# A change to a kernel

A Trainium2 kernel in Tile. Each change is traced through the code before it is run; then its result is given, and at the end why.

## The inputs

From the reference program:

~~~python
D_MODEL = 1024
BATCH = 1
SEQ = 512
DEPTH = 2
GRID_W = 64
CTX_LEN = 256
D_FF = ((8 * D_MODEL // 3 + 255) // 256) * 256
HALF_STEP = 0.5
N_MOD = 9
RMS_EPS = 1e-6
NEG_INF = -1e30
CONV_CH = D_MODEL // 4
CONV_K = 3
POOL_CH = D_MODEL // 4
POOL_WINDOWS = (2, 4, 8, 16)
POOL_GROUP = POOL_CH // 4
NA_HEAD_DIM = 64
NA_CH = D_MODEL // 2
NA_HEADS = NA_CH // NA_HEAD_DIM
NA_KH_MAX = 8
NA_KW = 16
NA_QC = 16
NA_KB = NA_QC + NA_KW - 1
D_MIX = CONV_CH + POOL_CH + NA_CH
OFF_B = CONV_CH
OFF_C = 2 * CONV_CH
OFF_P = 3 * CONV_CH
OFF_Q = 3 * CONV_CH + POOL_CH
OFF_K = OFF_Q + NA_CH
OFF_V = OFF_K + NA_CH
D_IN = OFF_V + NA_CH
kernel_name = 'hybrid_conv_pool_neighbourhood_macaron_dit'
_drawn_inputs = setup_inputs
def setup_inputs(seed: int = 0) -> dict:
    key = jax.random.key(seed)
    ks = jax.random.split(key, 16)
    f32 = jnp.float32
    nrm = lambda k, shape, s: jax.random.normal(k, shape, f32) * s
    return {
        'x': nrm(ks[0], (BATCH, SEQ, D_MODEL), 1.0),
        'c': nrm(ks[1], (BATCH, D_MODEL), 1.0),
        'ctx': nrm(ks[2], (BATCH, CTX_LEN, D_MODEL), 1.0),
        'c_ctx': nrm(ks[3], (D_MODEL,), 1.0),
        'w_mod': nrm(ks[4], (DEPTH, D_MODEL, N_MOD * D_MODEL), 0.5 * D_MODEL ** -0.5),
        'b_mod': nrm(ks[5], (DEPTH, N_MOD * D_MODEL), 0.01),
        'norm_g': 1.0 + nrm(ks[6], (DEPTH, 3, D_MODEL), 0.02),
        'ffn_w_in': nrm(ks[7], (DEPTH, 2, D_MODEL, 2 * D_FF), D_MODEL ** -0.5),
        'ffn_w_out': nrm(ks[8], (DEPTH, 2, D_FF, D_MODEL), D_FF ** -0.5),
        'w_in': nrm(ks[9], (DEPTH, D_MODEL, D_IN), D_MODEL ** -0.5),
        'conv_w': nrm(ks[10], (DEPTH, CONV_K, CONV_CH), CONV_K ** -0.5),
        'pool_w': nrm(ks[11], (DEPTH, len(POOL_WINDOWS), POOL_GROUP, POOL_GROUP), POOL_GROUP ** -0.5),
        'pool_scale': 1.0 + nrm(ks[12], (DEPTH, POOL_CH), 0.1),
        'rpb': nrm(ks[13], (DEPTH, NA_HEADS, 2 * NA_KH_MAX - 1, 2 * NA_KW - 1), 0.1),
        'w_out': nrm(ks[14], (DEPTH, D_MIX, D_MODEL), D_MIX ** -0.5),
        'final_g': 1.0 + nrm(ks[15], (D_MODEL,), 0.02),
    }
def setup_inputs(seed=0):
    import zlib
    import numpy as np
    out = dict(_drawn_inputs(seed))
    spreads = {}
    factors = {'b_mod': 3.664, 'norm_g': 4.777, 'pool_scale': 10.053, 'rpb': 55.624, 'final_g': 8.216}
    for name, (base, spread) in spreads.items():
        noise = np.random.default_rng([zlib.crc32(name.encode()), seed]).standard_normal(out[name].shape)
        drawn = base * np.exp(spread * noise) if base else spread * noise
        out[name] = __import__('jax').numpy.asarray(drawn.astype(out[name].dtype))
    for name, factor in factors.items():
        out[name] = (out[name] * factor).astype(out[name].dtype)
    return out
~~~

## The kernel

This version passes the check below. Parts that the changes do not touch are left out, as marked.

~~~python
import heapq
import numpy as np
import concourse.bass as bass
from concourse import mybir
F32 = mybir.dt.float32
F32R = mybir.dt.float32r
AF = mybir.ActivationFunctionType
OP = mybir.AluOpType
AX = mybir.AxisListType
PSUM = bass.MemoryType.PSUM
DRAM = bass.MemoryType.DRAM
P = 128
D = 1024
KT = 8
NX = 512
NCTX = 256
T = NX + NCTX
NF = 22
DEPTH = 2
EPS = 1e-6
CHUNKS = [[0, 1]] + [list(range(2 + 4 * i, 6 + 4 * i)) for i in range(5)]
UNIT = 1024
FFN_UNITS = 66
MIX_UNITS = 20
LAYER_UNITS = 2 * FFN_UNITS + MIX_UNITS + 8
MIX_TILES = [None, 8, 12, 4, 0, 9, 13, 2, 6, None, 10, 14, 5, 1, 11, 15, 3, 7]
X, C = (0, 512, 0), (512, 256, 1)
XA, XB = (0, 256, 0), (256, 256, 0)
C_C, C_B, C_G, C_FG, C_CW, C_PS, C_PW = 0, 16, 160, 208, 216, 228, 232
NPAR = 232 + 512
K_ID, K_MASK, K_INV, K_EDGE = 0, 128, 224, 226
NCONST = 226 + 32
def flat(ap):
    return ap.rearrange("p a c -> p (a c)")
class Builder:
    NSTG, NHL, NG, NWM = 3, 6, 6, 3
    def __init__(self, tc, nc, ins, out):
        self.tc, self.nc, self.ins, self.out = tc, nc, ins, out
        self.cnt = 0
        self.t = self.base = 0.0
        self.events = []
        self.busy = False
        self.ready = set()
        self.sqs = {}
        self.sq_rest = None
        self.mod_done = set()
    def nm(self, s):
        self.cnt += 1
        return f"{s}_{self.cnt}"
    def bank(self):
        return self.psum.tile([P, 512], F32, tag="b", name=self.nm("b"))
    def tmp(self):
        return self.work.tile([P, 512], F32, tag="tmp", name=self.nm("tmp"))
    def small(self, n):
        return self.pers.tile([P, n], F32, tag="small", bufs=16, name=self.nm("sm"))
    def mixt(self, shape, tag, bufs, dt=F32):
        return self.mix.tile(shape, dt, tag=tag, bufs=bufs, name=self.nm(tag))
    def defer(self, us, fn, tag=None):
        self.cnt += 1
        heapq.heappush(self.events, (max(self.t, self.base) + us, self.cnt, tag, fn))
    def take(self, e):
        self.busy, busy = True, self.busy
        self.base, base = e[0], self.base
        e[3]()
        self.base, self.busy = base, busy
    def adv(self, cols):
        self.t += cols / 2400.0
        while not self.busy and self.events and self.events[0][0] <= self.t:
            self.take(heapq.heappop(self.events))
    def flush(self, until, *tags):
        while not until():
            e = min(x for x in self.events if x[2] in tags)
            self.events.remove(e)
            heapq.heapify(self.events)
            self.take(e)
    def flush_tag(self, tag, *more):
        self.flush(lambda: all(e[2] != tag for e in self.events), tag, *more)
    def flush_all(self):
        while self.events:
            self.take(heapq.heappop(self.events))
    def init_stream(self):
        order = []
        for l in range(DEPTH):
            b = l * LAYER_UNITS
            order += range(b, b + FFN_UNITS + MIX_UNITS)
            wo = list(range(b + FFN_UNITS + MIX_UNITS, b + FFN_UNITS + MIX_UNITS + 8))
            order += wo + wo
            order += range(b + FFN_UNITS + MIX_UNITS + 8, b + LAYER_UNITS)
        self.order = order
        self.w_dma = self.w_split = self.w_used = self.w_base = 0
        self.stg, self.hl, self.w_low = {}, {}, {}
    def w_load(self, upto):
        while self.w_dma < min(upto, len(self.order)):
            t = self.pers.tile([P, UNIT], F32, tag="stg", bufs=self.NSTG, name=self.nm("stg"))
            self.nc.sync.dma_start(t, self.ins["w"][self.order[self.w_dma]])
            self.stg[self.w_dma] = t
            self.w_dma += 1
    def w_prep(self, upto):
        while self.w_split < min(upto, len(self.order)):
            u = self.w_split
            self.w_load(u + 1)
            t = self.pers.tile([P, 2, 8, P], F32R, tag="hl", bufs=self.NHL, name=self.nm("hl"))
            self.nc.scalar.copy(flat(t[:, 0]), self.stg[u])
            self.hl[u] = self.w_low[u] = t
            self.w_split += 1
            self.defer(1.2, lambda u=u: self.w_rest(u), "low")
    def w_rest(self, u):
        if u in self.w_low:
            t = self.w_low.pop(u)
            self.nc.vector.tensor_tensor(flat(t[:, 1]), self.stg.pop(u), flat(t[:, 0]).bitcast(F32), OP.subtract)
            self.defer(1.0, lambda: self.w_load(u + 1 + self.NSTG), "load")
    def w_next(self, more=False):
        if not more:
            self.w_base = self.w_used
        u = self.w_used
        self.w_prep(max(self.w_base + self.NHL - 1, u + 1))
        for i in sorted(self.w_low):
            if i <= u:
                self.w_rest(i)
        self.w_used += 1
        return self.hl.pop(u)
    def w_free(self):
        self.w_base += 1
        self.w_prep(self.w_base + self.NHL - 1)
    def mm(self, w, b, xs, first, last):
        mm = self.nc.tensor.matmul
        whi, wlo = w[:, 0, b, :], w[:, 1, b, :]
        for o, hi, lo in xs:
            mm(o, whi, hi, start=first, stop=False)
            mm(o, whi, lo, start=False, stop=False)
        for o, hi, lo in xs:
            mm(o, wlo, hi, start=False, stop=last)
        self.adv(3 * sum(x[1].shape[-1] for x in xs))
    def mm3(self, o, a, b, first=True, last=True):
        mm = self.nc.tensor.matmul
        mm(o, a[0], b[0], start=first, stop=False)
        mm(o, a[0], b[1], start=False, stop=False)
        mm(o, a[1], b[0], start=False, stop=last)
        n = 1
        for d in b[0].shape[1:]:
            n *= d
        self.adv(3 * n)
    def transposes(self, ps, srcs):
        for i, a in enumerate(srcs):
            self.nc.tensor.transpose(ps[:, i * P:(i + 1) * P], a, self.ident)
        self.adv(260 * len(srcs))
    def split(self, hi, lo, src, wait=1.0, tag="split", after=None):
        self.nc.scalar.copy(hi, src)
        def low():
            self.nc.vector.tensor_tensor(lo, src, hi.bitcast(F32), OP.subtract)
            if after is not None:
                after()
        self.defer(wait, low, tag)
    def mod_put(self, l, c0, n, v, src):
        nc = self.nc
        dst = self.M[l][:, v, c0:c0 + n]
        b = C_B + l * 72 + c0
        slot = c0 // 8
        nc.vector.tensor_tensor(dst, src, self.par[:, b:b + n], OP.add)
        if slot % 3 == 1:
            g = C_G + (l * 3 + slot // 3) * 8 + c0 % 8
            nc.vector.scalar_tensor_tensor(out=dst, in0=dst, scalar=1.0, in1=self.par[:, g:g + n], op0=OP.add, op1=OP.mult)
        elif slot in (2, 8):
            nc.vector.tensor_scalar(dst, dst, 0.5, None, OP.mult)
        self.mod_done.add((l, c0))
    def mod_add(self, acc, k, src):
        for v in range(2):
            sc = self.sc[:, 2 * k + v: 2 * k + v + 1]
            if k == 0:
                self.nc.vector.tensor_scalar(acc[:, v], src, sc, None, OP.mult)
            else:
                self.nc.vector.scalar_tensor_tensor(out=acc[:, v], in0=src, scalar=sc, in1=acc[:, v], op0=OP.mult, op1=OP.add)
    def mod_fold(self, l, c0, n, acc):
        for v in range(2):
            ps = self.bank()
            self.transposes(ps, [acc[:, v, b * P:(b + 1) * P] for b in range(n)])
            r = self.small(4)[:, :n]
            self.nc.vector.tensor_reduce(r, ps[:, :n * P].rearrange("p (b c) -> p b c", b=n), axis=AX.X, op=OP.add)
            self.mod_put(l, c0, n, v, r)
    def mod_acc(self, n):
        return self.wm_pool.tile([P, 2, n * P], F32, tag="acc", bufs=1, name=self.nm("acc"))
    def mod_chain(self, blocks):
        if not blocks:
            return
        l, cb = blocks[0]
        ts = []
        for kh in range(2):
            t = self.wm_pool.tile([P, 4, 512], F32, tag="wm", bufs=self.NWM, name=self.nm("wm"))
            self.nc.sync.dma_start(t, self.ins["wm"][l, cb, kh])
            ts.append(t)
        acc = []
        def step(k):
            if k == 0:
                acc.append(self.mod_acc(4))
            self.mod_add(acc[0], k, ts[k // 4][:, k % 4, :])
            if k < KT - 1:
                self.defer(self.mod_step, lambda: step(k + 1), "mod")
            else:
                self.defer(3.0, fold, "mod")
        def fold():
            self.mod_fold(l, cb * 4, 4, acc[0])
            self.mod_chain(blocks[1:])
        self.defer(8.0, lambda: step(0), "mod")
    def mcol(self, l, v, slot, k):
        self.flush(lambda: any((l, slot * 8 + k - j) in self.mod_done for j in range(k % 4 + 1)), "mod")
        return self.M[l][:, v, slot * 8 + k: slot * 8 + k + 1]
    def sq_add(self, st, k):
        nc = self.nc
        c0, n, _ = st
        xs = self.x[k][:, c0:c0 + n]
        if k == 0:
            a = self.sqs[st] = self.work.tile([P, 512], F32, tag="sqs", bufs=2, name=self.nm("sqs"))
            nc.scalar.activation(a[:, :n], xs, AF.Square)
            return
        a = self.sqs[st]
        sq = self.tmp()
        nc.scalar.activation(sq[:, :n], xs, AF.Square)
        self.sq_flush()
        self.sq_rest = lambda: nc.vector.tensor_tensor(a[:, :n], a[:, :n], sq[:, :n], OP.add)
    def sq_flush(self):
        if self.sq_rest is not None:
            self.sq_rest()
            self.sq_rest = None
    def rstd(self, st):
        nc = self.nc
        nb = st[1] // P
        self.sq_flush()
        a = self.sqs.pop(st)
        ps = self.bank()
        self.transposes(ps, [a[:, b * P:(b + 1) * P] for b in range(nb)])
        ms, r, t = (self.small(4)[:, :nb] for _ in range(3))
        nc.vector.tensor_reduce(ms, ps[:, :nb * P].rearrange("p (b c) -> p b c", b=nb), axis=AX.X, op=OP.add)
        nc.vector.tensor_scalar(ms, ms, 1.0 / D, EPS, OP.mult, OP.add)
        nc.scalar.activation(t, ms, AF.Sqrt)
        nc.vector.reciprocal(r, t)
        nc.vector.tensor_tensor(t, r, r, OP.mult)
        nc.vector.tensor_tensor(t, t, ms, OP.mult)
        nc.vector.tensor_scalar(t, t, -0.5, 1.5, OP.mult, OP.add)
        nc.vector.tensor_tensor(r, r, t, OP.mult)
        return r
    def spread(self, st, r):
        bc = self.bank()
        self.transposes(bc, [r[:, b:b + 1].broadcast_to([P, P]) for b in range(st[1] // P)])
        return bc
    def norm_tile(self, l, i, st, bc, k):
        nc = self.nc
        c0, n, v = st
        a, sh = self.mcol(l, v, 3 * i + 1, k), self.mcol(l, v, 3 * i, k)
        t, hf = self.tmp()[:, :n], self.tmp()[:, :n]
        hi, lo = self.hhi[k][:, c0:c0 + n], self.hlo[k][:, c0:c0 + n]
        nc.vector.tensor_tensor(t, self.x[k][:, c0:c0 + n], bc[:, :n], OP.mult)
        nc.scalar.activation(hi, t, AF.Identity, bias=sh, scale=a)
        nc.gpsimd.tensor_scalar(hf, t, a, sh, OP.mult, OP.add)
        def rest():
            nc.vector.tensor_tensor(lo, hf, hi.bitcast(F32), OP.subtract)
            self.ready.add((st, k))
        return rest
    def with_rstd(self, st, then, wait):
        tag = ("norm", st)
        def first():
            r = self.rstd(st)
            self.defer(2.3, lambda: then(self.spread(st, r)), tag)
        self.defer(wait, first, tag)
    def norm(self, l, i, st, wait):
        self.ready -= {(st, k) for k in range(KT)}
        tag = ("norm", st)
        def tiles(bc, k, rest):
            more = self.norm_tile(l, i, st, bc, k) if k < KT else None
            if rest is not None:
                rest()
            if k < KT:
                self.defer(1.3 * st[1] / 512 if k else 0.0, lambda: tiles(bc, k + 1, more), tag)
        self.with_rstd(st, lambda bc: tiles(bc, 0, None), wait)
    def h(self, st, k):
        self.flush(lambda: (st, k) in self.ready, ("norm", st))
        c = slice(st[0], st[0] + st[1])
        return self.hhi[k][:, c], self.hlo[k][:, c]
    def gemm_group(self, st, tiles, ks, wof, src):
        ps = {t: self.bank()[:, :st[1]] for t in tiles}
        for ki, k in enumerate(ks):
            hi, lo = src(k)
            for t in tiles:
                w, b = wof(t, k)
                self.mm(w, b, [(ps[t], hi, lo)], ki == 0, ki == len(ks) - 1)
        return ps
    def gemm_last(self, l, slot, streams, ks, wget, src, then, skip=0, free=0):
        for si, st in enumerate(streams):
            for gr in ((0, 1, 2, 3), (4,), (5,), (6,), (7,)) if si == 0 else ((n,) for n in range(8)):
                if si == 0 and gr[0] < skip:
                    continue
                ps = self.gemm_group(st, gr, ks, wget(gr), lambda k: src(st, k))
                for n in gr:
                    self.x_update(l, slot, st, n, ps[n])
                    self.sq_add(st, n)
                if free and si == len(streams) - 1 and gr[-1] % free == free - 1:
                    self.w_free()
            then(st, self.W1 if si == 0 else self.W2)
    def x_update(self, l, slot, st, n, ps):
        c0, w, v = st
        xs = self.x[n][:, c0:c0 + w]
        self.nc.vector.scalar_tensor_tensor(out=xs, in0=ps, scalar=self.mcol(l, v, slot, n), in1=xs, op0=OP.mult, op1=OP.add)
    def gate(self, f, a_ps, b_ps, c0, n):
        nc = self.nc
        s = self.tmp()[:, :n]
# ... lines 305 to 307 left out
        def prod():
            nc.vector.tensor_tensor(s, s, b_ps, OP.mult)
            self.defer(0.7, high, "gate")
        def high():
            nc.scalar.copy(hi, s)
            self.defer(0.7, low, "gate")
        def low():
            nc.vector.tensor_tensor(lo, s, hi.bitcast(F32), OP.subtract)
            self.g_cols[f] += n
        self.defer(0.6, prod, "gate")
    def joined(self, streams):
        return (X, C if C in streams else None)
    def ffn_in(self, f, streams):
        wa, wb = self.w_next(), self.w_next(True)
        _, part = self.joined(streams)
        bx = [self.bank() for _ in range(2)]
        bc = self.bank() if part else None
        for w, wt in enumerate((wa, wb)):
            for k in range(KT):
                xs = [(bx[w], self.hhi[k][:, :512], self.hlo[k][:, :512])]
                if part:
                    xs.append((bc[:, w * 256:(w + 1) * 256], self.hhi[k][:, 512:], self.hlo[k][:, 512:]))
                self.mm(wt, k, xs, k == 0, k == KT - 1)
        self.gate(f, bx[0], bx[1], 0, 512)
        if part:
            self.gate(f, bc[:, :256], bc[:, 256:], 512, 256)
    def ffn_in_first(self, fs, streams):
        ws = {}
        for f in fs:
            for w in (0, 1):
                ws[(f, w)] = self.w_next(len(ws) > 0)
        for st in streams:
            ps = self.gemm_group(st, list(ws), range(KT), lambda t, k: (ws[t], k), lambda k: self.h(st, k))
            for f in fs:
                self.gate(f, ps[(f, 0)], ps[(f, 1)], st[0], st[1])
    def ffn_out(self, l, slot, fs, streams, then=None):
        npu = 8 // len(fs)
        ws = []
        total = sum(s[1] for s in streams)
        def wof(n, f):
            if n // npu == len(ws):
                ws.append(self.w_next(then is not None and len(ws) > 0))
            return ws[n // npu], (n % npu) * len(fs) + fs.index(f)
        def src(st, f):
            self.flush(lambda: self.g_cols[f] == total, "gate")
            c = slice(st[0], st[0] + st[1])
            return self.g[f][:, 0, c], self.g[f][:, 1, c]
        if then is not None:
            self.gemm_last(l, slot, streams, fs, lambda gr: wof, src, then, free=npu)
            return
        full, part = self.joined(streams)
        for n in range(8):
            bx = self.bank()
            if part and n % 2 == 0:
                bc = self.bank()
            for fi, f in enumerate(fs):
                w, b = wof(n, f)
                xs = [(bx, *src(full, f))]
                if part:
                    xs.append((bc[:, n % 2 * 256:n % 2 * 256 + 256], *src(part, f)))
                self.mm(w, b, xs, fi == 0, fi == len(fs) - 1)
            self.x_update(l, slot, full, n, bx)
            if part and n % 2 == 1:
                for m in (n - 1, n):
                    self.x_update(l, slot, part, m, bc[:, m % 2 * 256:m % 2 * 256 + 256])
    def ffn(self, l, s, streams, mods, then, start=None):
        slot = 2 if s == 0 else 8
        self.g, self.g_cols = {}, dict.fromkeys(range(NF), 0)
        name = f"{l}{s}"
        with self.tc.tile_pool(name="wm" + name, bufs=1, reuse_waits="tile") as self.wm_pool, \
                self.tc.tile_pool(name="g" + name, bufs=1, reuse_waits="tile") as self.gpool:
            if start is not None:
                start()
            else:
                self.mod_chain(mods)
            pending = None
            for ci, fs in enumerate(CHUNKS):
                for f in fs:
                    self.g[f] = self.gpool.tile([P, 2, T], F32R, tag="g", bufs=self.NG, name=self.nm("g"))
                if ci == 0:
                    self.ffn_in_first(fs, streams)
                    if start is not None:
                        self.mod_chain(mods)
                else:
                    for i, f in enumerate(fs):
                        self.ffn_in(f, streams)
                        if i == 0:
                            self.ffn_out(l, slot, pending, streams)
                pending = fs
            self.flush_tag("mod")
            self.ffn_out(l, slot, pending, streams, then)
    def project(self, w, streams, step=None):
        pieces = [(st, self.bank()[:, :st[1]]) for st in streams]
        for k in range(KT):
            self.mm(w, k, [(ps, *self.h(st, k)) for st, ps in pieces], k == 0, k == KT - 1)
            if step is not None:
                step(k)
        return pieces
    def values(self, half, w, tiles):
        nc = self.nc
        st = X if tiles[0] < 4 else C
        bs = [self.bank()[:, :256] for _ in tiles]
        for k in range(KT):
            self.h(st, k)
            wt = w[k // 4]
            ws = [flat(wt[:, i])[:, k % 4 * 256:k % 4 * 256 + 256] for i in range(2)]
            for t, o in zip(tiles, bs):
                c = slice(t * P, t * P + P)
                self.mm3(o, (self.hhi[k][:, c], self.hlo[k][:, c]), ws, k == 0, k == KT - 1)
        for b in range(0, len(tiles), 2):
            sb = self.tmp()
            for i in range(2):
                nc.scalar.copy(sb[:, i * 256:(i + 1) * 256], bs[b + i])
            rows = self.vd[tiles[b] * P:(tiles[b] + 2) * P, half * 256:(half + 1) * 256]
            nc.sync.dma_start(rows.rearrange("(t p) n -> p t n", p=P), sb.rearrange("p (t n) -> p t n", t=2))
    def values_load(self, g):
        nc = self.nc
        vf = self.mixt([P, 10, P], "vf", 1)
        cols = slice(g * P, (g + 1) * P)
        rc = self.vd[0:512, cols].rearrange("(r c) n -> r c n", c=64)
        for j in range(4):
            c = (0, 8, 24, 32)[j]
            for rg in range(2):
                nc.sync.dma_start(vf[:, 2 * j + rg, :], rc[4 * rg:4 * rg + 4, c:c + 32, :])
        nc.sync.dma_start(vf[:, 8:10, :], self.vd[512:768, cols].rearrange("(t p) n -> p t n", p=P))
        return vf
    def tables(self, l, g):
        es = []
        src = self.rpbd[l]
        for h in range(2):
            e = self.mixt([P, 512], "E", 2)
            ap = bass.AP(tensor=src.tensor, offset=src.offset + (2 * g + h) * 24 * 1024 + 7 * 64 + 15,
                         ap=[[1024 - 64, 8], [1024 - 1, 16], [1, 496]])
            self.nc.sync.dma_start(e[:, :496], ap)
            es.append(e.rearrange("p (r c) -> p r c", r=8))
        return es
    def qk(self, which, w, streams, dst):
        sc = 0.125 if which == "q" else 1.0
        for st, ps in self.project(w, streams):
            c = slice(st[0], st[0] + st[1])
            hi, lo = dst[0][:, c], dst[1][:, c]
            if which == "q":
                q = self.tmp()[:, :st[1]]
                if st is X:
                    self.nc.scalar.activation(q.rearrange("p (j r c) -> p r j c", j=4, r=8), ps.rearrange("p (r j c) -> p r j c", r=8, j=4),
                                              AF.Copy, scale=sc)
# ... lines 454 to 456 left out
            self.split(hi, lo, ps, tag="qk")
    def attend(self, l, g, kinds, step, vf, E):
        nc = self.nc
        q, k = self.q, self.k
        items = [(kind, h) for kind in kinds for h in range(2)]
        st, pts = {}, {}
        vhl = []
        def load_v():
            vhl.append(self.mixt([P, 2, 10, P], "vhl", 1, F32R))
            self.split(vhl[0][:, 0], vhl[0][:, 1], vf, 1.5, "attend")
        def scores(i):
            kind, h = items[i]
            r = slice(64 * h, 64 * h + 64)
            s = self.bank()
            if kind < 4:
# ... lines 472 to 533 left out
        def apply(j):
# ... lines 535 to 547 left out
            else:
# ... lines 549 to 551 left out
                for h in range(2):
                    r = slice(64 * h, 64 * h + 64)
                    nc.scalar.copy(y[r, 512:768], o[r, h * 256:(h + 1) * 256])
        def begin(i):
            scores(i)
            self.defer(0.7, lambda: soft(i), "attend")
            self.defer(self.L1, lambda: scale(i), "attend")
            self.defer(self.L2, lambda: fold(i), "attend")
        def fold(i):
            flip(i)
            if i % 2 == 1:
                self.defer(self.L3, lambda: apply(i // 2), "attend")
        self.defer(self.LV if g % 2 == 0 else 0.0, load_v, "attend")
        for i in range(len(items)):
            self.defer(0.5 + i * step, lambda i=i: begin(i), "scores")
    def conv_in(self, streams):
        nc = self.nc
        z = self.mixt([P, 772], "z", 2)
        for c in (0, 513, 770):
            nc.vector.memset(z[:, c:c + 1], 0.0)
        for st, ps in self.project(self.w_next(), streams):
            p = 1 if st is X else 514
            nc.scalar.copy(z[:, p:p + st[1]], ps)
        for st, ps in self.project(self.w_next(), streams):
            p = 1 if st is X else 514
            nc.vector.tensor_tensor(z[:, p:p + st[1]], z[:, p:p + st[1]], ps, OP.mult)
        self.z = z
    def conv_out(self, l, j, streams):
        nc = self.nc
        z = self.z
        cw = [self.par[:, C_CW + (l * 2 + j) * 3 + i:C_CW + (l * 2 + j) * 3 + i + 1] for i in range(3)]
        n = 769 if len(streams) == 2 else 512
        u = self.mixt([P, 772], "z", 2)
        nc.vector.tensor_scalar(u[:, 1:1 + n], z[:, 1:1 + n], cw[1], None, OP.mult)
        for i in (0, 2):
            nc.vector.scalar_tensor_tensor(out=u[:, 1:1 + n], in0=z[:, i:i + n], scalar=cw[i], in1=u[:, 1:1 + n], op0=OP.mult, op1=OP.add)
        for st, ps in self.project(self.w_next(), streams):
            p = 1 if st is X else 514
            nc.vector.tensor_tensor(self.y_tile(j)[:, st[0]:st[0] + st[1]], u[:, p:p + st[1]], ps, OP.mult)
    def pool(self, l, j, streams, step=None):
        nc = self.nc
        inv = self.con[:, K_INV + j:K_INV + j + 1]
        edge = self.con[:, K_EDGE + 16 * j:K_EDGE + 16 * j + 16]
        pw = self.par[:, C_PW + (l * 2 + j) * P:C_PW + (l * 2 + j + 1) * P]
        psc = self.par[:, C_PS + l * 2 + j:C_PS + l * 2 + j + 1]
        for st, ps in self.project(self.w_next(), streams, step):
            c0, n, _ = st
            W = n + 24
            a, b = (self.mixt([P, 544], "pl", 2) for _ in range(2))
            v = self.tmp()[:, :n]
            nc.vector.memset(a[:, 0:12], 0.0)
            nc.vector.memset(a[:, 12 + n:W], 0.0)
            nc.scalar.copy(a[:, 12:12 + n], ps)
            nc.scalar.copy(v, ps)
            nc.vector.tensor_tensor(b[:, 1:W], a[:, 0:W - 1], a[:, 1:W], OP.add)
            if j == 0:
                nc.vector.tensor_copy(a[0:64, 12:12 + n], b[0:64, 12:12 + n])
                nc.vector.tensor_tensor(a[64:128, 12:12 + n], b[64:128, 11:11 + n], b[64:128, 13:13 + n], OP.add)
            else:
                nc.vector.tensor_tensor(a[:, 2:W - 1], b[:, 1:W - 2], b[:, 3:W], OP.add)
                nc.vector.tensor_tensor(b[:, 4:W - 3], a[:, 2:W - 5], a[:, 6:W - 1], OP.add)
                nc.vector.tensor_copy(a[0:64, 12:12 + n], b[0:64, 12:12 + n])
                nc.vector.tensor_tensor(a[64:128, 12:12 + n], b[64:128, 8:8 + n], b[64:128, 16:16 + n], OP.add)
            nc.vector.tensor_tensor(a[:, 12:20], a[:, 12:20], edge[:, 0:8], OP.mult)
            nc.vector.tensor_tensor(a[:, 4 + n:12 + n], a[:, 4 + n:12 + n], edge[:, 8:16], OP.mult)
            nc.vector.scalar_tensor_tensor(out=v, in0=a[:, 12:12 + n], scalar=inv, in1=v, op0=OP.mult, op1=OP.subtract)
            def last(c0=c0, n=n, v=v):
                o = self.bank()
                nc.tensor.matmul(o[:, :n], pw, v, start=True, stop=True)
                self.adv(4 * n)
                nc.scalar.activation(self.y_tile(2 + j)[:, c0:c0 + n], o[:, :n], AF.Copy, scale=psc)
            self.defer(6.0, last, "pool")
    def mixing(self, l, want):
        nc = self.nc
        both = len(want) == 2
        step = self.STEP[0 if both else 1]
        kinds = [0, 1, 2, 3, 4] if both else [0, 1, 2, 3]
        cols = T if both else NX
        self.vd = self.dram.tile([T, 512], F32, tag="vd", name=self.nm("vd"))
        qt = lambda n: [self.mixt([P, T], f"{n}{i}", 1, F32R) for i in range(2)]
        vf = {}
        for g in range(4):
            if g == 0:
                wv = [self.w_next(), self.w_next(True)]
                self.values(0, wv, (0, 1, 2, 3))
                E = self.tables(l, 0)
                self.q, self.k = qt("q"), qt("k")
                wq, wk = self.w_next(True), self.w_next(True)
                self.qk("q", wq, [X], self.q)
                self.qk("k", wk, [X], self.k)
                self.values(0, wv, (4, 5))
                vf[0] = self.values_load(0)
                if both:
                    self.qk("q", wq, [C], self.q)
                self.qk("k", wk, [C], self.k)
                self.y = {}
                for i, k in enumerate((4, 0, 5, 6, 2, 7, 1, 3)):
                    self.defer(i * 3.0, lambda k=k: self.park(k, cols), "park")
                self.flush_tag("qk")
            else:
                if g == 2:
                    wv = [self.w_next(), self.w_next(True)]
                    self.values(1, wv, (0, 1, 2, 3))
                    self.values(1, wv, (4, 5))
                w = self.w_next()
                pieces = []
                self.flush_tag("scores", "attend")
                E = self.tables(l, g)
                vf[g] = self.values_load(g)
                q, k = qt("q"), qt("k")
                self.qk("q", w, want, q)
                self.qk("k", self.w_next(), [X, C], k)
                self.flush_tag("qk")
                self.flush_tag("attend")
                self.q, self.k = q, k
            self.attend(l, g, kinds, step, vf[g], E)
            if g % 2 == 0:
                self.conv_in(want)
            else:
                self.conv_out(l, g // 2, want)
                self.pool(l, g // 2, want, self.y_step(cols) if g == 3 else None)
    def park(self, k, cols):
        self.nc.sync.dma_start(self.xd[k, :, :cols], self.x[k][:, :cols])
        self.y[k] = self.xy.tile([P, T], F32, tag="xy", name=self.nm("y"))
    def y_tile(self, k):
        self.flush(lambda: k in self.y, "park")
        return self.y[k]
    def y_split(self, k):
        nc = self.nc
        cols = self.y_cols
        self.split(self.hhi[k][:, :cols], self.hlo[k][:, :cols], self.y[k][:, :cols], 1.0, ("y", k))
        x = self.xy.tile([P, T], F32, tag="xy", name=self.nm("x"))
        self.xs[k] = x
        self.defer(3.0, lambda: nc.sync.dma_start(x[:, :cols], self.xd[k, :, :cols]), "x")
    def y_step(self, cols):
        self.y_cols, self.xs = cols, {}
        def step(k):
            if k in (0, 1, 4, 5, 6):
                self.defer(1.0, lambda: self.y_split(k), ("y", k))
        return step
    def mix_out(self, l, streams, then):
        ws = {}
        def wget(gr):
            for n in gr:
                ws[n] = self.w_next(n > gr[0])
            return lambda n, k: (ws[n], k)
        def y(st, k):
            if k not in self.xs and k in (2, 3, 7):
                if k == 7:
                    self.flush_tag("scores", "attend")
                self.flush_tag("attend" if k == 7 else "pool")
                self.y_split(k)
            self.flush_tag(("y", k))
            c = slice(st[0], st[0] + st[1])
            return self.hhi[k][:, c], self.hlo[k][:, c]
        st = streams[0]
        ps = self.gemm_group(st, (0, 1, 2, 3), [0, 1, 4, 5, 6, 2, 3, 7], wget((0, 1, 2, 3)), lambda k: y(st, k))
        self.flush_tag("x")
        self.x = [self.xs[k] for k in range(KT)]
        for n in range(4):
            self.x_update(l, 5, st, n, ps[n])
            self.sq_add(st, n)
        self.gemm_last(l, 5, streams, range(KT), wget, y, then, skip=4)
    def start(self):
        nc = self.nc
        w = {}
        def load(*idx):
            for i in idx:
                w[i] = self.wm_pool.tile([P, 8, 256], F32, tag="wm", bufs=self.NWM, name=self.nm("wm"))
                nc.sync.dma_start(w[i], self.ins["wm0"][i])
        def tensor(c0, w):
            ps = self.bank()
            for k in range(KT):
                nc.tensor.matmul(ps[:2, :256], self.sc[:, 2 * k: 2 * k + 2], w[:, k, :], start=(k == 0), stop=(k == KT - 1))
            row = self.tmp()
            nc.scalar.copy(row[:2, :256], ps[:2, :256])
            pc = self.bank()
            for b in range(2):
                nc.tensor.transpose(pc[:, 2 * b: 2 * b + 2], row[:2, b * P:(b + 1) * P], self.ident[:2, :2])
            for v in range(2):
                self.mod_put(0, c0, 2, v, pc[:, v:4:2])
        load(0, 1)
        for k in range(KT):
            nc.sync.dma_start(self.x[k][:, :512], self.ins["x"][k, :, :512])
        self.w_load(self.NSTG)
        load(2)
        for k in range(KT):
            self.sq_add(X, k)
        tensor(0, w[0])
        tensor(8, w[1])
        load(3)
        for k in range(KT):
            nc.sync.dma_start(self.x[k][:, 512:], self.ins["x"][k, :, 512:])
        bc = {X: self.spread(X, self.rstd(X))}
        def pre(st, k):
            if st is X:
                self.norm_tile(0, 0, X, bc[X], k)()
                if k % 2 == 1 and k < 7:
                    g = (k + 1) // 2
                    if g < 3:
                        load(2 * g + 2, 2 * g + 3)
                    acc = self.mod_acc(2)
                    for kk in range(KT):
                        self.mod_add(acc, kk, w[2 * g][:, kk, :])
                    tensor(8 + 2 * g, w[2 * g + 1])
                    self.mod_fold(0, 2 * g, 2, acc)
                if k == 4:
                    for kk in range(KT):
                        self.sq_add(C, kk)
                    bc[C] = self.spread(C, self.rstd(C))
            else:
                self.norm_tile(0, 0, C, bc[C], k)()
        for st in (X, C):
            for k in range(KT):
                self.defer(0.0, lambda st=st, k=k: pre(st, k), ("norm", st))
    def build(self):
        tc, nc = self.tc, self.nc
        self.NPB, self.L1, self.L2, self.L3, self.LV = 3, 3.5, 6.0, 4.0, 12.0
        self.W1, self.W2 = 1.5, 8.0
        self.STEP = (4.0, 3.6)
        self.mod_step = 1.5
        with tc.tile_pool(name="psum", bufs=8, space=PSUM, reuse_waits="tile") as self.psum, \
                tc.tile_pool(name="dram", bufs=1, space=DRAM) as self.dram, \
                tc.tile_pool(name="pers", bufs=1) as self.pers, \
                tc.tile_pool(name="xy", bufs=8) as self.xy, \
                tc.tile_pool(name="work", bufs=5, reuse_waits="tile") as self.work, \
                tc.manual_schedule():
            pers = self.pers
            self.par = pers.tile([P, NPAR], F32, name="par")
            self.con = pers.tile([P, NCONST], F32, name="con")
            nc.sync.dma_start(self.par, self.ins["par"])
            nc.sync.dma_start(self.con, self.ins["con"])
            self.ident = self.con[:, K_ID:K_ID + P]
            self.sc = pers.tile([P, 16], F32, name="sc")
            nc.scalar.activation(self.sc, self.par[:, C_C:C_C + 16], AF.Silu)
            self.M = [pers.tile([P, 2, 72], F32, name=f"M{l}") for l in range(DEPTH)]
            self.hhi = [pers.tile([P, T], F32R, name=f"hhi{k}") for k in range(KT)]
            self.hlo = [pers.tile([P, T], F32R, name=f"hlo{k}") for k in range(KT)]
            self.rpbd = [self.dram.tile([8, 24, 1024], F32, name=f"rpbd{l}") for l in range(DEPTH)]
            self.xd = self.dram.tile([KT, P, T], F32, name="xd")
            self.x = [self.xy.tile([P, T], F32, tag="xy", name=self.nm("x")) for _ in range(KT)]
            self.init_stream()
            for l in range(DEPTH):
                first = [(0, cb) for cb in range(4, 18)] if l == 0 else [(1, cb) for cb in range(8, 18)]
                self.ffn(l, 0, [X, C], first, lambda *a: self.norm(l, 1, *a), self.start if l == 0 else None)
                if l == 0:
                    for ll in range(DEPTH):
                        nc.sync.dma_start(self.rpbd[ll], self.ins["rpb"][ll].unsqueeze(1).broadcast_to([8, 24, 1024]))
                post = [X, C] if l == 0 else [XA, XB]
                with tc.tile_pool(name=f"mix{l}", bufs=1, reuse_waits="tile") as self.mix:
                    self.mixing(l, [X, C] if l == 0 else [X])
                    self.mix_out(l, post, lambda *a: self.norm(l, 2, *a))
                second = [(1, cb) for cb in range(8)] if l == 0 else []
                self.ffn(l, 1, post, second, (lambda *a: self.norm(1, 0, *a)) if l == 0 else self.finish)
            self.flush_all()
    def finish(self, st, wait):
        nc = self.nc
        c0, n, _ = st
        def last(bc):
            for k in range(KT):
                o = self.tmp()[:, :n]
                fg = self.par[:, C_FG + k:C_FG + k + 1]
                nc.vector.scalar_tensor_tensor(out=o, in0=self.x[k][:, c0:c0 + n], scalar=fg, in1=bc[:, :n], op0=OP.mult, op1=OP.mult)
                nc.sync.dma_start(self.out[k, :, c0:c0 + n], o)
        self.with_rstd(st, last, wait)
def _weights(ffn_w_in, ffn_w_out, w_in, w_out):
    units = []
    def ffn(l, s):
        a = ffn_w_in[l, s].reshape(KT, P, 2, NF, P).transpose(3, 2, 1, 0, 4).reshape(NF, 2, P, UNIT)
        b = ffn_w_out[l, s].reshape(NF, P, 8, P)
        pend = None
        def outs(fs):
            c = b[fs].transpose(1, 2, 0, 3).reshape(P, -1, UNIT)
            units.extend(c[:, i] for i in range(c.shape[1]))
        for ci, fs in enumerate(CHUNKS):
            for i, f in enumerate(fs):
                units.extend(a[f])
                if i == 0 and pend is not None:
                    outs(pend)
            pend = fs
        outs(pend)
    for l in range(DEPTH):
        ffn(l, 0)
        w = w_in[l].reshape(KT, P, 20, P)
        v = 0
        for t in MIX_TILES:
            if t is None:
                vs = w[:, :, 16 + 2 * v:18 + 2 * v].reshape(2, 4, P, 2 * P).transpose(0, 2, 1, 3).reshape(2, P, UNIT)
                units.extend(vs)
                v += 1
            else:
                units.append(w[:, :, t].transpose(1, 0, 2).reshape(P, UNIT))
        w = w_out[l].reshape(KT, P, 8, P)
        for n in range(8):
            units.append(w[:, :, n].transpose(1, 0, 2).reshape(P, UNIT))
        ffn(l, 1)
    return np.stack(units)
def _columns(a):
    return np.ascontiguousarray(a.reshape(-1, P).T)
def _params(c, c_ctx, b_mod, norm_g, final_g, conv_w, pool_scale, pool_w):
# ... lines 852 to 860 left out
    for l in range(DEPTH):
        for g in range(4):
            r = slice(64 * (g % 2), 64 * (g % 2) + 64)
            pw[r, l * 2 + g // 2, r] = pool_w[l, g]
    par[:, C_PW:C_PW + 512] = pw.reshape(P, 512)
# ... lines 866 to 883 left out
def kernel(x, c, ctx, c_ctx, w_mod, b_mod, norm_g, ffn_w_in, ffn_w_out, w_in, conv_w, pool_w, pool_scale, rpb, w_out, final_g):
# ... lines 885 to 902 left out
    arrays, ins = {}, {}
    for n, a in host.items():
        a = np.ascontiguousarray(a)
        arrays[f"in_{n}_dram"] = a
        ins[n] = nc.dram_tensor(f"in_{n}_dram", a.shape, mybir.dt.from_np(a.dtype), kind="ExternalInput").ap()
    out = nc.dram_tensor("out_0_dram", (KT, P, NX), F32, kind="ExternalOutput").ap()
# ... lines 909 to 913 left out
~~~

## The check

Each version is built for the chip and then run in the instruction-level simulator with its race detector on. The run must end, and the outputs must be finite and agree with the reference within bounds. A version can fail by a data race, a semaphore race, a deadlock, NaN or inf, wrong values, a read of memory that it has not written, or a refusal by the build. The simulator fills memory that was never written with NaN and refuses most reads of bytes that still belong to an earlier tile. Tile gives a tile its slot at its first write; tiles of one tag take their slots in the order in which the code first writes them, while other ready work may be reordered; a deadlock over slots is found when the kernel is built. The race detector takes semaphore waits and drains, with what follows from them, as order. Queue order serves between TensorE's matmuls and transposes, except in the row-tile case below; on another engine it does not order a compute instruction's write after an earlier compute instruction's read, whatever the distance. It also counts as data races, when nothing orders them, two engines on one PSUM bank and 32-partition quadrant, reads included; two matmuls from different row tiles of one tiling mode into one bank and quadrant; and two Pool instructions in which different Q7 cores both read or both write the same 16 partitions, the cores being counted from each operand's start partition. A wait on an engine's compute instruction covers its earlier compute instructions. Most reads of SBUF or PSUM bytes last written under another tensor's name are refused, padding included.

## Change 1, to the kernel above

~~~diff
--- before.py
+++ after.py
@@ -179,28 +179,33 @@
             self.mod_put(l, c0, n, v, r)
     def mod_acc(self, n):
         return self.wm_pool.tile([P, 2, n * P], F32, tag="acc", bufs=1, name=self.nm("acc"))
-    def mod_chain(self, blocks):
+    def mod_load(self, l, cb, kh):
+        t = self.wm_pool.tile([P, 4, 512], F32, tag="wm", bufs=self.NWM, name=self.nm("wm"))
+        self.nc.sync.dma_start(t, self.ins["wm"][l, cb, kh])
+        return t
+    def mod_chain(self, blocks, step=1.5, wait=8.0):
         if not blocks:
             return
-        l, cb = blocks[0]
-        ts = []
-        for kh in range(2):
-            t = self.wm_pool.tile([P, 4, 512], F32, tag="wm", bufs=self.NWM, name=self.nm("wm"))
-            self.nc.sync.dma_start(t, self.ins["wm"][l, cb, kh])
-            ts.append(t)
-        acc = []
-        def step(k):
-            if k == 0:
-                acc.append(self.mod_acc(4))
-            self.mod_add(acc[0], k, ts[k // 4][:, k % 4, :])
-            if k < KT - 1:
-                self.defer(self.mod_step, lambda: step(k + 1), "mod")
-            else:
-                self.defer(3.0, fold, "mod")
-        def fold():
-            self.mod_fold(l, cb * 4, 4, acc[0])
-            self.mod_chain(blocks[1:])
-        self.defer(8.0, lambda: step(0), "mod")
+        nxt = {}
+        def block(i, w):
+            l, cb = blocks[i]
+            acc = self.mod_acc(4)
+            more = i + 1 < len(blocks)
+            def add(k):
+                self.mod_add(acc, k, w[k // 4][:, k % 4, :])
+                if k == 4 and more:
+                    nxt[0] = self.mod_load(*blocks[i + 1], 0)
+            def fold():
+                self.mod_fold(l, cb * 4, 4, acc)
+                if more:
+                    nxt[1] = self.mod_load(*blocks[i + 1], 1)
+                    w2 = dict(nxt)
+                    self.defer(1.0, lambda: block(i + 1, w2), "mod")
+            for k in range(KT):
+                self.defer(k * step, lambda k=k: add(k), "mod")
+            self.defer(KT * step + 3.0, fold, "mod")
+        w = {kh: self.mod_load(*blocks[0], kh) for kh in range(2)}
+        self.defer(wait, lambda: block(0, w), "mod")
     def mcol(self, l, v, slot, k):
         self.flush(lambda: any((l, slot * 8 + k - j) in self.mod_done for j in range(k % 4 + 1)), "mod")
         return self.M[l][:, v, slot * 8 + k: slot * 8 + k + 1]
@@ -386,12 +391,10 @@
                     self.g[f] = self.gpool.tile([P, 2, T], F32R, tag="g", bufs=self.NG, name=self.nm("g"))
                 if ci == 0:
                     self.ffn_in_first(fs, streams)
-                    if start is not None:
-                        self.mod_chain(mods)
                 else:
                     for i, f in enumerate(fs):
                         self.ffn_in(f, streams)
-                        if i == 0:
+                        if i == (1 if start is not None and ci == 1 else 0):
                             self.ffn_out(l, slot, pending, streams)
                 pending = fs
             self.flush_tag("mod")
@@ -419,17 +422,19 @@
             for i in range(2):
                 nc.scalar.copy(sb[:, i * 256:(i + 1) * 256], bs[b + i])
             rows = self.vd[tiles[b] * P:(tiles[b] + 2) * P, half * 256:(half + 1) * 256]
-            nc.sync.dma_start(rows.rearrange("(t p) n -> p t n", p=P), sb.rearrange("p (t n) -> p t n", t=2))
+            nc.scalar.dma_start(rows.rearrange("(t p) n -> p t n", p=P), sb.rearrange("p (t n) -> p t n", t=2))
     def values_load(self, g):
         nc = self.nc
         vf = self.mixt([P, 10, P], "vf", 1)
         cols = slice(g * P, (g + 1) * P)
         rc = self.vd[0:512, cols].rearrange("(r c) n -> r c n", c=64)
-        for j in range(4):
-            c = (0, 8, 24, 32)[j]
-            for rg in range(2):
-                nc.sync.dma_start(vf[:, 2 * j + rg, :], rc[4 * rg:4 * rg + 4, c:c + 32, :])
-        nc.sync.dma_start(vf[:, 8:10, :], self.vd[512:768, cols].rearrange("(t p) n -> p t n", p=P))
+        def load():
+            for j in range(4):
+                c = (0, 8, 24, 32)[j]
+                for rg in range(2):
+                    nc.scalar.dma_start(vf[:, 2 * j + rg, :], rc[4 * rg:4 * rg + 4, c:c + 32, :])
+            nc.scalar.dma_start(vf[:, 8:10, :], self.vd[512:768, cols].rearrange("(t p) n -> p t n", p=P))
+        self.defer(4.0 if g % 2 == 0 else 0.0, load, "attend")
         return vf
     def tables(self, l, g):
         es = []
@@ -594,6 +599,7 @@
         edge = self.con[:, K_EDGE + 16 * j:K_EDGE + 16 * j + 16]
         pw = self.par[:, C_PW + (l * 2 + j) * P:C_PW + (l * 2 + j + 1) * P]
         psc = self.par[:, C_PS + l * 2 + j:C_PS + l * 2 + j + 1]
+        wait = 0.0
         for st, ps in self.project(self.w_next(), streams, step):
             c0, n, _ = st
             W = n + 24
@@ -603,24 +609,31 @@
             nc.vector.memset(a[:, 12 + n:W], 0.0)
             nc.scalar.copy(a[:, 12:12 + n], ps)
             nc.scalar.copy(v, ps)
-            nc.vector.tensor_tensor(b[:, 1:W], a[:, 0:W - 1], a[:, 1:W], OP.add)
-            if j == 0:
-                nc.vector.tensor_copy(a[0:64, 12:12 + n], b[0:64, 12:12 + n])
-                nc.vector.tensor_tensor(a[64:128, 12:12 + n], b[64:128, 11:11 + n], b[64:128, 13:13 + n], OP.add)
-            else:
-                nc.vector.tensor_tensor(a[:, 2:W - 1], b[:, 1:W - 2], b[:, 3:W], OP.add)
-                nc.vector.tensor_tensor(b[:, 4:W - 3], a[:, 2:W - 5], a[:, 6:W - 1], OP.add)
-                nc.vector.tensor_copy(a[0:64, 12:12 + n], b[0:64, 12:12 + n])
-                nc.vector.tensor_tensor(a[64:128, 12:12 + n], b[64:128, 8:8 + n], b[64:128, 16:16 + n], OP.add)
-            nc.vector.tensor_tensor(a[:, 12:20], a[:, 12:20], edge[:, 0:8], OP.mult)
-            nc.vector.tensor_tensor(a[:, 4 + n:12 + n], a[:, 4 + n:12 + n], edge[:, 8:16], OP.mult)
-            nc.vector.scalar_tensor_tensor(out=v, in0=a[:, 12:12 + n], scalar=inv, in1=v, op0=OP.mult, op1=OP.subtract)
+            tt, tc = nc.vector.tensor_tensor, nc.vector.tensor_copy
+            lower, upper = slice(0, 64), slice(64, 128)
+            steps = [lambda a=a, b=b, W=W: tt(b[:, 1:W], a[:, 0:W - 1], a[:, 1:W], OP.add)]
+            d = 1
+            if j == 1:
+                steps += [lambda a=a, b=b, W=W: tt(a[:, 2:W - 1], b[:, 1:W - 2], b[:, 3:W], OP.add),
+                          lambda a=a, b=b, W=W: tt(b[:, 4:W - 3], a[:, 2:W - 5], a[:, 6:W - 1], OP.add)]
+                d = 4
+            def ends(a=a, n=n):
+                tt(a[:, 12:20], a[:, 12:20], edge[:, 0:8], OP.mult)
+                tt(a[:, 4 + n:12 + n], a[:, 4 + n:12 + n], edge[:, 8:16], OP.mult)
+            def less(a=a, n=n, v=v):
+                nc.vector.scalar_tensor_tensor(out=v, in0=a[:, 12:12 + n], scalar=inv, in1=v, op0=OP.mult, op1=OP.subtract)
             def last(c0=c0, n=n, v=v):
                 o = self.bank()
                 nc.tensor.matmul(o[:, :n], pw, v, start=True, stop=True)
                 self.adv(4 * n)
                 nc.scalar.activation(self.y_tile(2 + j)[:, c0:c0 + n], o[:, :n], AF.Copy, scale=psc)
-            self.defer(6.0, last, "pool")
+            steps += [lambda a=a, b=b, n=n: tc(a[lower, 12:12 + n], b[lower, 12:12 + n]),
+                      lambda a=a, b=b, n=n, d=d: tt(a[upper, 12:12 + n], b[upper, 12 - d:12 - d + n], b[upper, 12 + d:12 + d + n], OP.add),
+                      ends, less]
+            for i, f in enumerate(steps):
+                self.defer(1.0 + wait + i * 1.2, f, "pool")
+            wait += len(steps) * 1.2
+            self.defer(2.5 + wait, last, "pool")
     def mixing(self, l, want):
         nc = self.nc
         both = len(want) == 2
@@ -735,31 +748,37 @@
             nc.sync.dma_start(self.x[k][:, :512], self.ins["x"][k, :, :512])
         self.w_load(self.NSTG)
         load(2)
-        for k in range(KT):
-            self.sq_add(X, k)
         tensor(0, w[0])
         tensor(8, w[1])
         load(3)
         for k in range(KT):
             nc.sync.dma_start(self.x[k][:, 512:], self.ins["x"][k, :, 512:])
+        for k in range(KT):
+            self.sq_add(X, k)
         bc = {X: self.spread(X, self.rstd(X))}
+        rest = [self.norm_tile(0, 0, X, bc[X], k) for k in range(2)]
+        for f in rest:
+            f()
+        load(4)
         def pre(st, k):
-            if st is X:
-                self.norm_tile(0, 0, X, bc[X], k)()
-                if k % 2 == 1 and k < 7:
-                    g = (k + 1) // 2
-                    if g < 3:
-                        load(2 * g + 2, 2 * g + 3)
-                    acc = self.mod_acc(2)
-                    for kk in range(KT):
-                        self.mod_add(acc, kk, w[2 * g][:, kk, :])
-                    tensor(8 + 2 * g, w[2 * g + 1])
-                    self.mod_fold(0, 2 * g, 2, acc)
-                if k == 4:
+            if st is X and k % 2 == 1 and k < 7:
+                g = (k + 1) // 2
+                acc = self.mod_acc(2)
+                for kk in range(KT):
+                    self.mod_add(acc, kk, w[2 * g][:, kk, :])
+                tensor(8 + 2 * g, w[2 * g + 1])
+                load(*((5, 6), (7,), ())[g - 1])
+                self.mod_fold(0, 2 * g, 2, acc)
+                rest = [self.norm_tile(0, 0, X, bc[X], kk) for kk in (k + 1, k + 2)]
+                for f in rest:
+                    f()
+                if k == 5:
+                    self.mod_chain([(0, cb) for cb in range(4, 18)], 1.3, 0.0)
+                if k == 3:
                     for kk in range(KT):
                         self.sq_add(C, kk)
                     bc[C] = self.spread(C, self.rstd(C))
-            else:
+            elif st is C:
                 self.norm_tile(0, 0, C, bc[C], k)()
         for st in (X, C):
             for k in range(KT):
~~~

### Trace

1. The hunks, in order.
- `mod_load`/`mod_chain`: loads one `wm` tile (NWM = 3) per call, prefetches the next block's halves, and queues all eight adds at once. Tags touched: `wm`, `acc` (bufs 1), event tag "mod".
- `ffn`: drops the `mod_chain(mods)` call after `ffn_in_first`; moves `ffn_out` from i = 0 to i = 1 for ci = 1 when `start` is given.
- `values`: the store to `vd` moves from the sync to the scalar queue.
- `values_load`: nine loads into `vf` (bufs 1) move to the scalar queue and are deferred under "attend".
- `pool`: the vector chain on `a`, `b` (tag `pl`, bufs 2) and `v` (tag `tmp`, bufs 5) becomes deferred lambdas under "pool".
- `start`: `sq_add` moves later, norm tiles go in pairs, `wm` loads are regrouped, and `mod_chain` starts at k = 5.

2. `mod_chain`, slots of `wm`. Block 0 holds w[0] and w[1]. At k = 4, `nxt[0] = self.mod_load(*blocks[i + 1], 0)` takes the third slot. At `fold`, adds 0..7 have all been issued, so `nxt[1]` can reuse the slot of w[0]. In a middle block the pair (nxt[0], nxt[1]) is live and the freed third slot serves the next k = 4. The last block has `more` false and loads nothing. Is `nxt` overwritten before it is read? `w2 = dict(nxt)` copies it first. `acc` has one buffer; the next `mod_acc(4)` is first written in the next block's k = 0 add, after `mod_fold` has read the old one. `flush_tag("mod")` keeps going because `fold` queues block i+1 before it returns. This closes.

3. `start`, slots of `wm`. `load(0, 1)` and `load(2)` fill three. Index 3 follows `tensor(0, w[0])`; index 4 follows `tensor(8, w[1])`. With g = 1, w[2] and w[3] are consumed before `load(5, 6)`. With g = 2, w[4] and w[5] are consumed before `load(7)`. With g = 3, w[6] and w[7] are used and nothing is loaded. `mod_chain` then loads two more, after those reads. Each slot's old reads precede the new write in code order.

4. `start`, norm tiles. Before the events, k = 0 and 1 run; at k = 1, 3, 5 the pairs (2, 3), (4, 5), (6, 7) run. That covers 0..7 once. Their modulation columns: `tensor(0)` and `tensor(8)` write columns 0, 1 and 8, 9. For g = 1, `mod_fold(0, 2, 2, acc)` writes columns 2, 3 and `tensor(10, ...)` writes 10, 11 before tiles 2 and 3. For g = 3 it is 6, 7 and 14, 15. Each column is written before its read. `bc[C]` is set at k = 3, before any C event. Each `tmp` holder finishes inside its own call to `f()`.

5. `ffn` order against the weight stream. `w_next` hands out units strictly in `self.order`, which is a plain range over the first FFN. `_weights`, unchanged, packs chunk 1 as `units.extend(a[f])` and then, at `if i == 0 and pend is not None`, `outs(pend)`. So the units are: a[0], a[1] (0..3), a[2] (4, 5), outs of chunk 0 (6, 7), a[3] (8, 9). Chunk 0 has two members, so npu = 4 and outs is two units. The changed kernel for l = 0, s = 0 calls `ffn_in(2)` (units 4, 5), then `ffn_in(3)` (units 6, 7), then `ffn_out` (units 8, 9). Does any printed line re-sort the stream? `init_stream` does not; the host preparation inside `kernel` is left out, and no hunk reaches it. On the printed lines `ffn_in(3)` multiplies by output weights and `ffn_out` by input weights, giving finite but wrong values if a run is reached. As for `g`, NG = 6 and 2 + 4 tiles fit, so no slot trouble arises here.

6. `values` and `values_load`. The store is an SBUF to DRAM copy on the scalar queue, which the Trainium skill lists as an HWDGE issuer, so the move is legal. The `vd` write and read are accesses to one tile, so Tile gives the load a wait on the stores. Could `load_v` read `vf` before it is written? For g = 0, `load` is queued at +4.0 and `load_v` later at +12.0, both popped in time order. For g = 1..3, `flush_tag("attend")` issues `load` before `attend` starts. Is the old `vf` still unread when the new one is first written? `load_v` plus its low half end near 13.5, while the last "scores" event of the earlier group is at 36.5 (10 items, step 4.0) or 25.7 (8 items, step 3.6), and `flush_tag("scores", "attend")` precedes the new `values_load`. This closes.

7. `pool`, tag `pl`. The line kept is `a, b = (self.mixt([P, 544], "pl", 2) for _ in range(2))`: two slots for the tag, two tiles per stream. In layer 0, g = 1, `want` is `[X, C]`, so the loop has two trips. `project` returns a finished list, so no `self.adv` runs between the two trips.
- Trip X (n = 512, W = 536): `nc.vector.memset(a[:, 0:12], 0.0)` is a1's first write, slot 0. The copies follow. The first write of b1 is now inside the queued `steps[0]` at 1.0.
- Trip C (n = 256, W = 280): `nc.vector.memset(a[:, 0:12], 0.0)` is a2's first write, slot 1, while b1 is still unwritten.

8. Does anything pop X's chain between the trips? Pops happen in `adv` and in the flushes. The second trip's body has memsets, scalar copies, `self.tmp()` and `defer`, none of which calls them. So the code order is a1, a2, then b1, b2. When `steps[0]` of X runs, `tt(b[:, 1:W], a[:, 0:W - 1], a[:, 1:W], OP.add)` is b1's first write and needs a slot. Both slots belong to a1 and a2.
- a1 is released only after X's `less`, which reads `a[:, 12:12 + n]`, as written from b1 in X's copy steps.
- a2 is released only after C's `less`, queued `wait` = 5 × 1.2 = 6.0 later than X's.

So b1 waits for a release whose accessors themselves need b1. If slots were instead dealt at the `tile()` call, a2 would take a1's slot and its memset would wait for a1's later reads, with X's chain behind that memset on the vector queue; the cycle would remain.

9. Does the earlier form share this? There, trip X wrote b1 and read a1 for the last time in `scalar_tensor_tensor` inside the trip, so both `pl` tiles were done with before a2's memset. The deferral is what removes that. Layer 1 has `want = [X]`, a single trip, and pairs a1, b1 normally; layer 0 is enough for the cycle.

10. Other parts of `pool`. The lambdas bind `a`, `b`, `W`, `n`, `d` and `v` as defaults, so late binding does no harm. The local name `tc` shadows nothing that `pool` uses. For j = 0, d = 1 gives slices 11 and 13; for j = 1, d = 4 gives 8 and 16; both match the old code. The two `v` tiles stay live longer among five `tmp` buffers; that is secondary to step 8.

11. Ranking. The slot cycle in `pl` (steps 7 and 8) depends on code order alone and is found when the kernel is built, before any value is computed. The weight-order fault in step 5 would give wrong values, but only in a run. The forecast is a deadlock over the two `pl` slots in layer 0's first `pool` call.

Verdict before the run: it deadlocks (chance of passing: 3 in 100).

### Result

The version deadlocked.

~~~text
DeadlockException: Deadlock detected!
Tile stg_1461_6525 (needed by I-6526, InstDMACopy from kernel.py::95) is waiting for a slot of tag 'stg' of pool 'pers' (bufs=3); all of that tag's slots are held by stg_1316_6117, stg_1354_6229, stg_1393_6352.
Tile pl_1434_6479 (needed by I-6510, InstTensorTensor from kernel.py::614) is waiting for a slot of tag 'pl' of pool 'mix0' (bufs=2); all of that tag's slots are held by pl_1433_6478, pl_1442_6485.
If the tiles on a line above must be live at the same time, raise bufs= for their tag or give some of them another tag.
  line 928, in kernel: with tile.TileContext(nc) as tc:
~~~

## Trying a fix

Steps 7 and 8 found it: pl_1434 is b1, wanted at line 614; pl_1433 and pl_1442 are a1 and a2. This repair gives b1 room beside both; b takes the idle "z" slots. Step 5's weight-order slip is mended in `_weights`.

~~~diff
--- before.py
+++ after.py
@@ -604,5 +604,5 @@
             c0, n, _ = st
             W = n + 24
-            a, b = (self.mixt([P, 544], "pl", 2) for _ in range(2))
+            a, b = self.mixt([P, 544], "pl", 2), self.mixt([P, 544], "z", 2)
             v = self.tmp()[:, :n]
             nc.vector.memset(a[:, 0:12], 0.0)
@@ -846,5 +846,5 @@
             for i, f in enumerate(fs):
                 units.extend(a[f])
-                if i == 0 and pend is not None:
+                if i == (1 if l == 0 and s == 0 and ci == 1 else 0) and pend is not None:
                     outs(pend)
             pend = fs
~~~

Both a tiles fit in "pl", and `conv_out` has issued its last use of both "z" tiles before `pool`. The last b read is due under 12 us later, while `values(1, ...)` alone advances about 15 us before `conv_in` needs "z". No space is added. The packer now matches `ffn`. Risks are a left-out line using "z" or sorting weights, and longer-held `tmp` tiles in `attend`; a pass is likely. Chance of passing: 84 in 100.

The patched version passed the check.

The run confirms that `b` in the idle "z" slots ends the deadlock and that values agree with `_weights` repacked; neither edit ran alone, and the patched version was not run on a chip. It cures the fault. No order is forced between the trips, and the change stays whole. What it gives up is independence: the next `conv_in` now depends on `pool`'s queued chain having finished with "z".

## Why change 1 failed

The deciding rule is that a tile takes its slot at its first write, so queueing a first write also queues the claim to a slot. It is a builder rule, which the message bears out. The message's `stg` line names no separate fault: neither edit touches that tag, and the patched version was built. Before the change each trip wrote `b` and finished with both tiles before the next memset. A second rule decides the weight order: `w_next` hands out units by position, so `_weights` must pack them as `ffn` calls for them.

On a chip. The build stops while the instructions are being ordered, so no program exists and nothing reaches a chip.

The trace in hindsight. Steps 7 and 8 decided it. One statement in step 6 is too broad: "`load_v` plus its low half end near 13.5" applies to g = 0 and 2 only, since `self.LV if g % 2 == 0 else 0.0` gives about 1.5 for odd g. The step's 36.5 and 25.7 are right, and its conclusion stands. In step 4, only `hf` is last read inside `f()`; `t` is last read in `norm_tile`, and the four tiles of a pair fit the five `tmp` slots. The weight-order fault of step 5 follows from the printed lines. The patched version mends it in `_weights`, but its wrong values were not run.

To carry over. When a loop body's vector work is turned into queued events, list for each tag the first writes in the new code order, across all trips, and check that no unwritten tile waits for slots whose holders are all released only by work that needs that tile or stands behind its first write. When calls that draw from a packed stream change places, check the packer as well.
